# A change to a kernel

A Trainium2 kernel in raw Bass. Each change is traced through the code before it is run; then its result is given, and at the end why.

## The inputs

From the reference program:

~~~python
D_MODEL = 1024
BATCH = 1
SEQ = 128
DEPTH = 2
DEC_BATCH = 1
DEC_SEQ = 512
PAST_LEN = 128
GRID_W = 64
N_HEADS = 8
HEAD_DIM = 64
W_ATT = N_HEADS * HEAD_DIM
NA_ROWS = 8
NA_COLS = 16
NA_SPAN = 2 * NA_COLS
ROPE_BASE = 10000.0
Q_BLOCK = 128
W_CONV = 512
CONV_K = 31
W_POOL = 512
POOL_WINDOWS = (2, 4, 8, 16)
POOL_GROUP = W_POOL // len(POOL_WINDOWS)
W_SGU = 512
SGU_GROUPS = 4
SGU_GROUP_W = W_SGU // SGU_GROUPS
SGU_CHUNK = 128
N_BRANCH = 4
BRANCH_W = 512
N_EXPERTS = 16
EC_CAPACITY = 2
D_EXPERT = 1024
EPS = 1e-6
NEG_INF = -1e30
IN_SIZES = (W_ATT, W_ATT, W_ATT, 2 * W_CONV, W_POOL, W_SGU, W_SGU, N_BRANCH * D_MODEL)
D_IN = sum(IN_SIZES)
IN_SPLITS = tuple(int(s) for s in np.cumsum(IN_SIZES)[:-1])
kernel_name = "hybrid_diffusion_parallel_mixer_step"
_drawn_inputs = setup_inputs
def setup_inputs(seed: int = 0) -> dict:
    key = jax.random.key(seed)
    ks = iter(jax.random.split(key, 40))
    nrm = lambda shape, s: jax.random.normal(next(ks), shape, jnp.float32) * s
    D = D_MODEL
    return {
        'x_prompt': nrm((BATCH, SEQ, D), 1.0),
        'x_sample': nrm((DEC_BATCH, DEC_SEQ, D), 1.0),
        'cache_k': nrm((DEC_BATCH, DEPTH, N_HEADS, PAST_LEN, HEAD_DIM), 1.0),
        'cache_v': nrm((DEC_BATCH, DEPTH, N_HEADS, PAST_LEN, HEAD_DIM), 1.0),
        'c': nrm((DEC_BATCH, D), 1.0),
        'c_ctx': nrm((D,), 1.0),
        'w_ada': nrm((DEPTH, D, 6 * D), 0.5 * D ** -0.5),
        'b_ada': nrm((DEPTH, 6 * D), 0.02),
        'norm1_g': 1.0 + nrm((DEPTH, D), 0.02),
        'w_in': nrm((DEPTH, D, D_IN), D ** -0.5),
        'rpb': nrm((DEPTH, N_HEADS, 2 * NA_ROWS - 1, 2 * NA_COLS - 1), 0.1),
        'conv_w': nrm((DEPTH, CONV_K, W_CONV), CONV_K ** -0.5),
        'conv_b': nrm((DEPTH, W_CONV), 0.02),
        'conv_ln_g': 1.0 + nrm((DEPTH, W_CONV), 0.02),
        'conv_ln_b': nrm((DEPTH, W_CONV), 0.02),
        'pool_w': nrm((DEPTH, len(POOL_WINDOWS), POOL_GROUP, POOL_GROUP), POOL_GROUP ** -0.5),
        'pool_scale': 1.0 + nrm((DEPTH, W_POOL), 0.02),
        'sgu_ln_g': 1.0 + nrm((DEPTH, W_SGU), 0.02),
        'sgu_ln_b': nrm((DEPTH, W_SGU), 0.02),
        'sgu_w': nrm((DEPTH, SGU_GROUPS, SGU_CHUNK, SGU_CHUNK), SGU_CHUNK ** -0.5),
        'sgu_b': 1.0 + nrm((DEPTH, SGU_GROUPS, SGU_CHUNK), 0.02),
        'w_branch': nrm((DEPTH, N_BRANCH, BRANCH_W, D), BRANCH_W ** -0.5),
        'w_out': nrm((DEPTH, D, D), D ** -0.5),
        'norm2_g': 1.0 + nrm((DEPTH, D), 0.02),
        'w_router': nrm((DEPTH, D, N_EXPERTS), D ** -0.5),
        'w1': nrm((DEPTH, N_EXPERTS, D, D_EXPERT), D ** -0.5),
        'w3': nrm((DEPTH, N_EXPERTS, D, D_EXPERT), D ** -0.5),
        'w2': nrm((DEPTH, N_EXPERTS, D_EXPERT, D), D_EXPERT ** -0.5),
        'final_g': 1.0 + nrm((D,), 0.02),
    }
def setup_inputs(seed=0):
    import zlib
    import numpy as np
    out = dict(_drawn_inputs(seed))
    spreads = {}
    factors = {'cache_k': 3.915,
     'cache_v': 3.288,
     'norm1_g': 2.902,
     'rpb': 8.0,
     'conv_b': 7.116,
     'conv_ln_g': 8.0,
     'conv_ln_b': 21.395,
     'pool_scale': 8.0,
     'sgu_ln_g': 8.0,
     'sgu_ln_b': 8.0,
     'sgu_b': 8.0,
     'norm2_g': 6.863,
     'final_g': 7.448}
    for name, (base, spread) in spreads.items():
        noise = np.random.default_rng([zlib.crc32(name.encode()), seed]).standard_normal(out[name].shape)
        drawn = base * np.exp(spread * noise) if base else spread * noise
        out[name] = __import__('jax').numpy.asarray(drawn.astype(out[name].dtype))
    for name, factor in factors.items():
        out[name] = (out[name] * factor).astype(out[name].dtype)
    return out
~~~

## The kernel

This version passes the check below. Parts that the changes do not touch are left out, as marked.

~~~python
from contextlib import ExitStack
import numpy as np
import concourse.bass as bass
from concourse import mybir
F32 = mybir.dt.float32
U32 = mybir.dt.uint32
ALU = mybir.AluOpType
ACT = mybir.ActivationFunctionType
AX = mybir.AxisListType.X
P = 128
LAYERS = 2
D = 1024
KC = D // P
LAT, CTX = 512, 128
TOK = LAT + CTX
HALF = TOK // 2
TT = TOK // P
HEADS, HD = 8, 64
PAIRS = HEADS // 2
GRID_W, ROWS, COLS = 64, LAT // 64, 16
BW = 512
BC = BW // P
# ... lines 23 to 29 left out
NE = 16
CAPL, CAPC = 2 * LAT // NE, 2 * CTX // NE
CAP = CAPL + CAPC
HALVES = 2 * NE
EPS = 1e-6
NEG = -1e30
SLOTS = 3
# ... lines 37 to 53 left out
TILE_AT = [{_t: _n for _n, _t in enumerate(_tiles)} for _tiles in TILES]
# ... lines 55 to 64 left out
EXP_BLOCKS = 6
FIRST_BLOCKS, LOOP_BLOCKS, LAST_BLOCKS = 4, 3 * (HALVES - 2), 2
STAGES = 4
MIX_AT, EXP_AT, _at = [], [], 0
for _l in range(LAYERS):
    MIX_AT.append(_at)
    _at += len(MIX_ORDER[_l]) + (len(NEXT_ADA) if _l == 0 else 0)
    EXP_AT.append(_at)
    _at += EXP_BLOCKS * NE
BLOCK_AT = [{_b: MIX_AT[_l] + _n for _n, _b in enumerate(MIX_ORDER[_l])} for _l in range(LAYERS)]
for _n, _b in enumerate(NEXT_ADA):
    BLOCK_AT[1][_b] = EXP_AT[0] - len(NEXT_ADA) + _n
def tile_count(phase, m):
    return sum(name != "ada" for name, _ in TILES[0][:TILE_AT[0][phase, m] + 1])
def staged_before(l, n):
# ... lines 80 to 85 stand in the diff
SQ_AT, ADD_AT, NORM_AT = {}, {}, {}
_sq = _add = _norm = 0
# ... lines 88 to 94 stand in the diff
PER_LAYER = dict(
    x_stored=16, x_back=16, params_in=16, cache_in=32, ffn_zeroed=32, pads_zero=1,
    tile_done=33, conv_sig=8, conv_in=8, pool_in=8, u_ready=4, zv_ready=5, q_in=8, k_in=8, v_in=8,
    conv_summed=1, conv_mean=1, conv_centred=8, conv_var=1, conv_norm=6, conv_ready=4,
    pool_d=4, poolw_done=4, pool_ready=8, sgu_norm=5, sgu_mixed=4, sgu_ready=4, turned=8, roped=8,
    v_turned=5, v_tok=5, prob_pad=1, bias_built=24,
    s_done=20, s_ready=40, p_exp=40, p_norm=40, p_turned=40, pt_ready=40, o_done=20, o_ready=8,
    gate_done=32, gate_sig=64, br_done=32, br_used=32, out_done=8, x_mixed=16,
# ... lines 103 to 109 stand in the diff
        out[name] = at
        at += n
    return out, at
PAR, NPAR = _layout([("b_ada", 48), ("g1", KC), ("g2", KC), ("conv_b", BC), ("conv_g", BC),
                     ("conv_beta", BC), ("pool_scale", BC), ("conv_w", BC * TAPS), ("router", KC * NE),
                     ("pool_w", BW), ("sgu_w", BW), ("sgu_g", BW), ("sgu_beta", BW), ("sgu_b", BW)])
CON, NCON = _layout([("cos", LAT), ("sin", LAT), ("ident", P), ("ones", P), ("perm", P),
# ... lines 117 to 121 left out
def step_kernel(nc, a):
    with ExitStack() as ctx:
        def sb(name, n):
            return ctx.enter_context(nc.sbuf_tensor(name, [P, n], F32))
        def sem(name):
            return ctx.enter_context(nc.semaphore(name))
        ring = sb("ring", SLOTS * 4096)
# ... lines 129 to 131 left out
        region_b = sb("region_b", 3 * BC * TOK + BC * 656)
        region_r = sb("region_r", 7168)
# ... lines 134 to 136 left out
        sig = sb("sig", 2 * TOK)
        rstd = sb("rstd", 656)
# ... lines 139 to 142 left out
        PS = [ctx.enter_context(nc.psum_tensor(f"ps{i}", [P, 2, 512], F32)) for i in range(4)]
# ... lines 144 to 149 left out
        ones, ident, perm = con("ones", P), con("ident", P), con("perm", P)
        cosT, sinT = con("cos", LAT), con("sin", LAT)
        mod3 = mod[:, :].rearrange("p (c g) -> p c g", g=2)
        msc = mscale[:, :].rearrange("p (n k g) -> p n k g", n=2, g=2)
        sq2 = sq[:, :].rearrange("p (b t) -> p b t", b=2)
# ... lines 155 to 183 left out
        gv = region_x[:, 2560:5120].rearrange("p (t c) -> p t c", t=TT)
        mixed = region_x[:, 1920:2560]
        nmax, rsum, rinv = small[:, 0:2], small[:, 2:4], small[:, 4:6]
        stats6 = small[:, 8:38].rearrange("p (t s) -> p t s", t=TT)
        stats2 = small[:, 38:48].rearrange("p (t s) -> p t s", t=TT)
        vroot = small[:, 48:53]
        merged = region_x[:, :].rearrange("p (k t) -> p k t", k=KC)
        h_tok = region_x[:, :].rearrange("p (t d) -> p t d", t=TT)
        ffn_tok = h_tok
        xs_half = [region_b[0:CAP, b * 512:(b + 1) * 512] for b in range(2)]
        xs_first, xs_rows = region_b[0:CAP, 0:D], region_r[0:CAP, 640:640 + D]
        y_tok = region_b[0:CAP, D:2 * D]
        affT = region_r[0:NE, 1664:2304]
        stage = [region_b[:, 2048:6144], region_b[:, 6144:10240], hT[:, 0:4096], region_x[:, 0:4096]]
        xs = region_r[:, 0:KC * CAP].rearrange("p (k c) -> p k c", k=KC)
        HC = 4 * CAP
        sil = [region_r[:, 3200 + b * HC:3200 + (b + 1) * HC] for b in range(2)]
        xs_next = region_r[:, 3840:3840 + KC * CAP]
        act = region_r[:, 4608:4608 + KC * CAP].rearrange("p (f c) -> p f c", f=KC)
        yT = region_r[:, 5632:5632 + HC].rearrange("p (k c) -> p k c", k=4)
        logit_row = region_r[:, 2560:3200].rearrange("p (b t) -> p b t", b=2)
        affW = region_r[0:NE, 640:1280]
        best = region_r[0:NE, 1280:1280 + CAP]
        best_at = region_r[0:NE, 1408:1408 + CAP]
        aff = rstd[:, 0:80].rearrange("p (t e) -> p t e", t=TT)
        best_raw = region_r[0:NE, 1536:1536 + CAP].bitcast(U32)
# ... lines 210 to 221 stand in the diff
            squared square_used norm_sum var_ready root_ready xr_ready h_ready hc_ready ada_rows ada_row_in ada_turned ada_part_in ada_half mod_sum mod_ready
            tile_done conv_sig conv_in pool_in u_ready zv_ready q_in k_in v_in
            pads_zero conv_summed conv_mean conv_centred conv_var conv_norm conv_ready
            pool_d poolw_done pool_ready sgu_norm sgu_mixed sgu_ready turned roped
            v_turned v_tok prob_pad bias_built
            s_done s_ready p_exp p_norm p_turned pt_ready o_done o_ready
            gate_done gate_sig br_done br_used out_done x_mixed
# ... lines 229 to 235 stand in the diff
            n = {}
            def inc(ins, name=own, by=1):
                n[name] = n.get(name, 0) + by
                ins.then_inc(S[name], by)
                return n[name]
            def link(ins, name=own):
                eng.wait_ge(S[name], inc(ins, name))
            return link, inc
        def needs(eng, l):
            def need(name, n):
                eng.wait_ge(S[name], l * PER_LAYER[name] + n)
            return need
        @block.sync
        def _(sp):
            def load(n, src):
                s = n % SLOTS
                sp.wait_ge(slot_used[s], first_in_slot(n) + 1)
                sp.dma_start(ring[:, s * 4096:(s + 1) * 4096], src).then_inc(slot_loaded[s], 16)
            sp.dma_start(region_m[:, :], a["x0"]).then_inc(start_in, 16)
# ... lines 255 to 263 stand in the diff
                        return a["w_first"][l, n]
                    n -= FIRST_BLOCKS
                    return a["w_exp"][l, n // 3, n % 3] if n < LOOP_BLOCKS else a["w_last"][l, n - LOOP_BLOCKS]
                def load_stage(n):
                    if n >= SLOTS + STAGES:
                        before = EXP_AT[l] + n - STAGES
                        sp.wait_ge(slot_loaded[before % SLOTS], 16 * (first_in_slot(before) + 1))
                    at = (n - SLOTS) % STAGES
                    sp.dma_start(stage[at], expert_block(n)).then_inc(stage_in[at], 16)
# ... lines 273 to 275 left out
                load_stage(SLOTS)
                load_stage(SLOTS + 1)
                if l == 0:
                    for n, b in enumerate(NEXT_ADA):
                        load(BLOCK_AT[1][b], a["w_ada"][n])
                for n in range(SLOTS):
                    load(EXP_AT[l] + n, expert_block(n))
                need("h2_turned", TT)
                load_stage(SLOTS + 2)
# ... lines 285 to 290 stand in the diff
            sp.wait_ge(stored, 16 * KC)
            sp.wait_ge(kv_stored, 2 * 16 * LAYERS)
        @block.tensor
        def _(pe):
# ... lines 295 to 300 left out
            def weights(n, turns=0):
                s = n % SLOTS
                pe.wait_ge(slot_loaded[s], 16 * (first_in_slot(n) + 1 + turns))
                return ring[:, s * 4096:(s + 1) * 4096].rearrange("p (k n) -> p k n", k=KC)
            def read(n):
                pending.append(n % SLOTS)
            def columns(split):
                return ((0, 0, HALF), (1, HALF, TOK)) if split == "half" else ((0, 0, LAT), (1, LAT, TOK))
            def over_partitions(ps, total, ranges, done):
                for b, t0, t1 in ranges:
# ... lines 311 to 318 stand in the diff
            def layer(l):
                need = needs(pe, l)
                block_at = BLOCK_AT[l]
                tile = [0]
                def evacuated(name, m):
# ... lines 324 to 326 left out
                    signal, each = {"pool": ("pool_in", 2), "u": ("u_ready", 1), "v": ("zv_ready", 1), "q": ("q_in", 2),
                                    "k": ("k_in", 2), "val": ("v_in", 2)}[name]
                    return signal, each * (m + 1)
# ... lines 330 to 339 left out
                def project(w, m, split):
# ... lines 341 to 403 left out
                pe.wait_ge(S["square_used"], ADD_AT["conv", l] + BC - 1)
# ... lines 405 to 458 left out
                def scores(u):
# ... lines 460 to 467 left out
                    rows = [slice(hb * HD, (hb + 1) * HD) for hb in range(2)]
# ... lines 469 to 489 left out
                def weigh_values(u):
# ... lines 491 to 497 left out
                    for i, (_, n, src) in enumerate(chunks):
                        for hb in range(2):
                            rows, cols = slice(hb * HD, (hb + 1) * HD), slice((2 * m + hb) * HD, (2 * m + hb + 1) * HD)
# ... lines 501 to 521 left out
                for o, n in enumerate(GATE_ORDER):
                    base = block_at["gate", 2 * n]
                    split = "group" if n == 1 else "half"
# ... lines 525 to 611 left out
                last.then_inc(S["logit_turned"], 1)
# ... lines 613 to 626 left out
                pe.transpose(PS[3][0:CAP, 0, NE:2 * NE], best_at, ident[0:NE, 0:NE]).then_inc(S["best_turned"], 1)
# ... lines 628 to 634 left out
                def turn_rows(g, b=0):
                    if type(g) is int and g < 2:
                        pe.wait_ge(rows_in[0], l * (8 * NE) + 16)
# ... lines 638 to 643 left out
                def turn_y(j):
# ... lines 645 to 649 left out
                    last.then_inc(S["y_turned"], 1)
                def expert_block(n, turns, ps, moving, done):
                    w = weights(EXP_AT[l] + n, turns)
                    for m in range(4):
                        for k in range(KC):
                            for at in range(0, P, WCOLS):
                                z = (m, k, at) == (3, KC - 1, P - WCOLS)
                                ins = (pe.matmul if z else mm)(
                                    ps[at:at + WCOLS, m * CAP:(m + 1) * CAP],
# ... lines 659 to 661 left out
                    read(EXP_AT[l] + n)
                def expert_half(i, n, turns, second):
# ... lines 664 to 667 left out
                    if type(i) is not int or i:
                        need("xs_parked", i)
                    turn_rows(i + 2)
                    if type(i) is not int or i:
                        need("b_used", i)
                    expert_block(n + 1, turns, b_ps, xs, "b_done")
                    if second:
                        turn_y(i - 3)
                        need("act_ready", i - 1)
                        expert_block(n + 2, turns, y_ps, act, "y_done")
                turn_rows(0, 0)
                turn_rows(1, 1)
                expert_half(0, 0, 0, False)
# ... lines 681 to 701 stand in the diff
            for l in range(LAYERS):
                layer(l)
        @block.scalar
        def _(sc):
            sc.dma_start(cond[:, :], a["cond"]).then_inc(cond_in, 16)
            sc.dma_start(consts[:, :], a["consts"]).then_inc(start_in, 16)
            sc.wait_ge(cond_in, 16)
# ... lines 709 to 717 stand in the diff
                sc.activation(ap, ap, ACT.Sqrt).then_inc(S["root_ready"], 1)
            def modulate(l, norm):
                at = KC * NORM_AT["mix" if norm else "in", l]
                sc.wait_ge(S["mod_ready"], 2 * l + norm + 1)
                for k in range(KC):
                    sc.wait_ge(S["xr_ready"], at + k + 1)
                    sc.activation(h[:, k, 0:LAT], h[:, k, 0:LAT], ACT.Identity, scale=msc[:, norm, k, 0:1],
                                  bias=mod3[:, 24 * norm + k, 0:1]).then_inc(S["h_ready"], 1)
# ... lines 726 to 734 left out
            def layer(l):
# ... lines 736 to 768 left out
                for c in range(BC):
# ... lines 770 to 772 left out
                    for b, t0, t1 in ((0, 0, LAT), (1, LAT, TOK)):
                        sc.activation(sig2[:, c % 2, t0:t1], ps[:, b, 0:t1 - t0], ACT.Sigmoid).then_inc(S["conv_sig"], 1)
# ... lines 775 to 803 left out
                sc.activation(rstd[:, 0:CLEN], rstd[:, 0:CLEN], ACT.Sqrt).then_inc(S["root_ready"], 1)
                def pool_out(g):
                    need("poolw_done", g + 1)
                    for b, t0, t1 in ((0, 0, LAT), (1, LAT, TOK)):
                        sc.activation(br_pool[:, g, t0:t1], PS[3][:, b, 0:t1 - t0], ACT.Copy,
                                      scale=par("pool_scale", BC)[:, g:g + 1]).then_inc(S["pool_ready"], 1)
                def by_group(phase, m, dst, ctx_dst, scale, name):
                    ps = tile_of(phase, m)
                    sc.activation(group_major(dst), in_rows(ps[:, 0, :]), ACT.Copy, scale=scale).then_inc(S[name], 1)
# ... lines 813 to 815 left out
                for m in range(PAIRS):
                    by_group("q", m, qs[:, m, 0:LAT], qs[:, m, LAT:TOK], HD ** -0.5, "q_in")
                    if m == 1:
                        root(3 * l + 2, vroot)
                        for c in range(BC):
                            need("conv_norm", 2 + c + 1)
                            sc.activation(br_conv[:, c, 0:CLEN], br_conv[:, c, 0:CLEN], ACT.Silu,
                                          scale=par("conv_g", BC)[:, c:c + 1],
                                          bias=par("conv_beta", BC)[:, c:c + 1]).then_inc(S["conv_ready"], 1)
# ... lines 825 to 837 left out
                def copy_turned(u, hb):
# ... lines 839 to 842 left out
                    if hb == 0:
                        sc.activation(sig[:, TOK:TOK + n * P], PS[2][:, 1, 0:n * P], ACT.Copy).then_inc(S["pt_ready"], 1)
# ... lines 845 to 891 left out
                sc.activation(logit_row, PS[3][:, :, 0:HALF], ACT.Copy).then_inc(S["logit_rows"], 1)
# ... lines 893 to 898 left out
                sc.activation(affT[:, 0:LAT], PS[2][0:NE, 0, :], ACT.Copy).then_inc(S["aff_copied"], 1)
                sc.activation(affT[:, LAT:TOK], PS[2][0:NE, 1, 0:CTX], ACT.Copy).then_inc(S["aff_copied"], 1)
                def h_rows_out(t):
# ... lines 902 to 905 left out
                    sc.dma_start(a["h_tok"][t * P:(t + 1) * P, :], h_tok[:, t, :]).then_inc(S["h2_stored"], 16)
# ... lines 907 to 916 left out
                h_rows_out(4)
                if l + 1 < LAYERS:
# ... lines 919 to 929 stand in the diff
                sc.sem_inc(S["y_scaled"], 2)
                for i in range(HALVES):
# ... lines 932 to 937 left out
                    n = (blocks_of(i)[2] or 0) + SLOTS
                    if SLOTS < n < EXP_BLOCKS * NE:
                        at, slot = (n - SLOTS) % STAGES, (EXP_AT[l] + n) % SLOTS
                        sc.wait_ge(stage_in[at], 16 * (staged_before(l, n) + 1))
                        sc.wait_ge(slot_used[slot], first_in_slot(EXP_AT[l] + n) + 1)
                        sc.activation(ring[:, slot * 4096:(slot + 1) * 4096], stage[at], ACT.Copy)\
# ... lines 944 to 956 stand in the diff
                layer(l)
        @block.vector
        def _(v):
            link, inc = linker(v, "dve_step")
            def add_square(key, k, n):
                v.wait_ge(S["squared"], SQ_AT[key] + k + 1)
                link(v.tensor_tensor(rstd[:, 0:n], rstd[:, 0:n], sq2[:, k % 2, 0:n], ALU.add), "square_used")
            def inverse_root(key, roots):
                v.wait_ge(S["norm_sum"], NORM_AT[key] + 1)
                inc(v.tensor_scalar(rstd[:, 0:TOK].rearrange("p (b t) -> p b t", b=2), PS[2][:, :, 0:HALF],
                                    1.0 / D, EPS, ALU.mult, ALU.add), "var_ready")
                v.wait_ge(S["root_ready"], roots)
                link(v.reciprocal(rstd[:, 0:TOK], rstd[:, 0:TOK]))
            def normalise(key, roots):
                inverse_root(key, roots)
                for k in range(KC):
                    v.tensor_tensor(h[:, k, :], x[:, k, :], rstd[:, 0:TOK], ALU.mult).then_inc(S["xr_ready"], 1)
            def modulation(l, norm, g, raw):
                n0, n1 = (0, 4 * ADA_EARLY[l]) if norm == 0 else (4 * ADA_EARLY[l], 48)
                v.wait_ge(S["mod_sum"], ADA_BLOCKS * l + n1 // 4)
                link(v.tensor_tensor(mod3[:, n0:n1, :], raw[:, n0:n1, :],
                                     par("b_ada", 48)[:, n0:n1].unsqueeze(2).broadcast_to([P, n1 - n0, 2]), ALU.add))
                link(v.scalar_tensor_tensor(msc[:, norm], mod3[:, 24 * norm + 8:24 * norm + 16, :], 1.0,
                                            par(g, KC).unsqueeze(2).broadcast_to([P, KC, 2]), ALU.add, ALU.mult),
                     "mod_ready")
            def layer(l):
                need = needs(v, l)
                if l == 0:
                    for k in range(1, KC):
                        add_square(("in", 0), k, TOK)
                    normalise(("in", 0), 1)
                    need("params_in", 16)
                    modulation(0, 0, "g1", mod3)
                need("pads_zero", 1)
                def conv_input(c):
                    need("conv_sig", 2 * (c + 1))
                    tile = (f"conv{c // 2}", 2 * (c % 2) + 1)
# ... lines 994 to 997 left out
                    v.tensor_tensor(yp[:, 2 * CPAD + LAT:2 * CPAD + TOK], ps[:, 1, 0:CTX], sig2[:, c % 2, LAT:TOK],
                                    ALU.mult).then_inc(S["conv_in"], 1)
# ... lines 1000 to 1013 left out
                for c in range(BC):
                    for b, t0, t1 in ((0, 0, LAT), (1, CCTX, CLEN)):
                        v.scalar_tensor_tensor(br_conv[:, c, t0:t1], PS[3][:, b, 0:t1 - t0], -1.0 / BW,
                                               br_conv[:, c, t0:t1], ALU.mult, ALU.add).then_inc(S["conv_centred"], 1)
# ... lines 1018 to 1081 left out
                def normed(u, hb):
# ... lines 1083 to 1085 left out
                    v.tensor_scalar(prob[:, hb, lo:448], prob[:, hb, lo:448], rinv[:, hb:hb + 1], None,
                                    ALU.mult).then_inc(S["p_norm"], 1)
# ... lines 1088 to 1109 left out
                for o, n in enumerate(GATE_ORDER):
                    for m in range(KC):
# ... lines 1112 to 1116 left out
                        dst = merged[:, m, :] if o == 0 else gate
# ... lines 1118 to 1134 left out
                for m in range(KC):
# ... lines 1136 to 1138 left out
                    if m >= 2:
                        add_square(("mix", l), m - 1, TOK)
                add_square(("mix", l), KC - 1, TOK)
                normalise(("mix", l), 4 * l + 4)
                need("logit_turned", 1)
                v.wait_ge(S["xr_ready"], KC * NORM_AT["mix", l] + KC)
                by_grp = PS[2][:, :, :].rearrange("p b n -> p (b n)")[:, 0:TOK]\
                    .rearrange("p (t g s) -> p t s g", t=TT, g=4)[:, :, 0:NE, :]
                link(v.tensor_reduce(aff, by_grp, AX, ALU.add))
                link(v.tensor_reduce(rt_max, aff, AX, ALU.max))
                link(v.tensor_tensor(aff, aff, rt_max.unsqueeze(2).broadcast_to([P, TT, NE]), ALU.subtract), "logit_sub")
                need("aff_exp", 1)
                link(v.tensor_reduce(rt_sum, aff, AX, ALU.add))
                link(v.reciprocal(rt_sum, rt_sum))
                link(v.tensor_tensor(aff, aff, rt_sum.unsqueeze(2).broadcast_to([P, TT, NE]), ALU.mult), "aff_ready")
                need("aff_copied", 2)
                link(v.tensor_copy(affW, affT))
                for c0, t0, t1, cap in ((0, 0, LAT, CAPL), (CAPL, LAT, TOK, CAPC)):
                    for c in range(c0, c0 + cap, 8):
                        link(v.max(best[:, c:c + 8], affW[:, t0:t1]))
                        link(v.max_index(best_raw[:, c:c + 8], best[:, c:c + 8], affW[:, t0:t1]))
                        if c + 8 < c0 + cap:
                            link(v.match_replace(affW[:, t0:t1], best[:, c:c + 8], affW[:, t0:t1], -1.0))
                link(v.tensor_copy(best_at[:, 0:CAPL], best_raw[:, 0:CAPL]))
                link(v.tensor_scalar(best_at[:, CAPL:CAP], best_raw[:, CAPL:CAP], float(LAT), None, ALU.add), "best_found")
                need("best_turned", 1)
                for half in range(2):
# ... lines 1166 to 1171 stand in the diff
                    need("y_done", j + 1)
                    need("y_turned", j + 1)
                    v.tensor_copy(flat(yT), PS[1][:, 0, 0:HC]).then_inc(S["y_copied"], 1)
                def to_ring(m):
                    n = m + SLOTS
                    if n >= EXP_BLOCKS * NE:
                        return
                    at, slot = (n - SLOTS) % STAGES, (EXP_AT[l] + n) % SLOTS
                    v.wait_ge(stage_in[at], 16 * (staged_before(l, n) + 1))
                    v.wait_ge(slot_used[slot], first_in_slot(EXP_AT[l] + n) + 1)
                    v.tensor_copy(ring[:, slot * 4096:(slot + 1) * 4096], stage[at]).then_inc(slot_loaded[slot], 16)
                v.sem_inc(S["y_copied"], 1)
# ... lines 1184 to 1186 left out
                for i in range(HALVES):
                    e, half = divmod(i, 2)
                    need("rows_turned", i + 3)
# ... lines 1190 to 1195 stand in the diff
                        inc(v.tensor_tensor(sil[0], PS[0][:, 1, 0:HC], sil[0], ALU.mult), "b_used")
                    elif e < NE - 1:
                        need("xs_parked", i + 1)
                        v.tensor_copy(flat(xs), xs_next).then_inc(S["xs_ready"], 2)
                    to_ring(w3)
                    if e:
                        copy_y(i - 2)
# ... lines 1203 to 1221 stand in the diff
            for l in range(LAYERS):
                layer(l)
            inverse_root(("in", LAYERS), 4 * LAYERS + 1)
            for k in range(KC):
                v.scalar_tensor_tensor(h[:, k, :], x[:, k, :], con("final_g", KC)[:, k:k + 1], rstd[:, 0:TOK],
                                       ALU.mult, ALU.mult).then_inc(out_ready, 1)
        @block.gpsimd
        def _(g):
            g.wait_ge(start_in, 16 * 2)
            link, inc = linker(g, "pool_step")
            def ada_sum(l, n, raw):
                g.wait_ge(S["ada_part_in"], ADA_BLOCKS * l + n + 1)
                link(g.tensor_tensor(ada_part[:, :, 0:2, :], ada_part[:, :, 0:2, :], ada_part[:, :, 2:4, :], ALU.add),
                     "ada_half")
                g.tensor_tensor(raw[:, 4 * n:4 * n + 4, :], ada_part[:, :, 0, :], ada_part[:, :, 1, :],
                                ALU.add).then_inc(S["mod_sum"], 1)
            def modulate_context(l, norm):
                at = KC * NORM_AT["mix" if norm else "in", l]
                g.wait_ge(S["mod_ready"], 2 * l + norm + 1)
                for k in range(KC):
                    g.wait_ge(S["xr_ready"], at + k + 1)
                    g.tensor_scalar(h[:, k, LAT:TOK], h[:, k, LAT:TOK], msc[:, norm, k, 1:2],
                                    mod3[:, 24 * norm + k, 1:2], ALU.mult, ALU.add).then_inc(S["hc_ready"], 1)
# ... lines 1245 to 1253 stand in the diff
                first = ADA_EARLY[l] + 2
                early = sums.index(ADA_EARLY[l])
                for n in sums[:early]:
                    ada_sum(l, n, mod3)
                modulate_context(l, 0)
                for n in sums[early:sums.index(first)]:
                    ada_sum(l, n, mod3)
                for c in range(BC):
                    w = 2 << c
                    if c == 1:
                        ada_sum(l, first, mod3)
# ... lines 1265 to 1267 left out
                    for d in range(c + 1):
                        dst = (psum_a, psum_b)[d % 2]
                        width -= 1 << d
                        link(g.tensor_tensor(dst[:, 0:width], src[:, 0:width], src[:, 1 << d:(1 << d) + width], ALU.add))
                        src = dst
                    off = PPAD - w // 2
                    edge = con("edge", 64)[:, c * 16:(c + 1) * 16]
                    for t0, n in ((0, LAT), (PCTX - PPAD, CTX)):
                        for e, at in enumerate((off + t0, off + t0 + n - 8)):
                            link(g.tensor_tensor(src[:, at:at + 8], src[:, at:at + 8], edge[:, e * 8:(e + 1) * 8], ALU.mult))
# ... lines 1278 to 1286 left out
                for head in range(HEADS):
# ... lines 1288 to 1293 left out
                    for var in range(3):
                        at = WIDE // 3 - 8 * var
                        g.tensor_tensor(
                            bias_m[:, head % 2, var, :].rearrange("p (g r j) -> p g r j", g=4, r=ROWS),
                            bias_w[:, :, at:at + 32].rearrange("p r (g j) -> p g r j", g=4),
                            mask[:, var, :].rearrange("p (g j) -> p g j", g=4).unsqueeze(2).broadcast_to([P, 4, ROWS, 8]),
                            ALU.add).then_inc(S["bias_built"], 1)
# ... lines 1301 to 1308 left out
                need("h2_stored", 16 * TT)
# ... lines 1310 to 1316 left out
                def split_rows(n):
                    e = min(n, HALVES - 1) // 2
                    g.wait_ge(rows_in[e % 2], l * (8 * NE) + 16 * (e // 2 + 1))
                    need("rows_turned", n if n > 2 else 1)
# ... lines 1321 to 1327 stand in the diff
                                                 out_offset=bass.IndirectOffsetOnAxis(ap=slot_row[:, e:e + 1], axis=0))\
                                .then_inc(rows_added[0], 16)
                        return
                    need("y_scaled", j + 3)
                    g.indirect_dma_start(out=a["ffn_rows"], in_=y_tok[:, half * 512:(half + 1) * 512], in_offset=None,
                                         compute_op=ALU.add,
                                         out_offset=bass.IndirectOffsetOnAxis(ap=slot_half[:, j:j + 1], axis=0))\
                        .then_inc(rows_added[half], 16)
# ... lines 1336 to 1338 left out
                for i in range(HALVES):
                    n = i + 3
                    if n < HALVES + 2:
                        split_rows(n)
                        if n % 2 and n // 2 + 1 < NE:
# ... lines 1344 to 1351 stand in the diff
    return min(max(cb * COLS - COLS // 2, 0), GRID_W - 2 * COLS)
def attention_units():
# ... lines 1354 to 1362 left out
def _constants():
    half, nf = HD // 2, HD // 4
    inv = (1.0 / (10000.0 ** (np.arange(nf) / nf))).astype(np.float32)
    tok = np.arange(LAT).reshape(ROWS, 8, 8).transpose(1, 0, 2).reshape(-1)
    out = np.zeros((P, NCON), np.float32)
    cos, sin = np.zeros((HD, LAT), np.float32), np.zeros((HD, LAT), np.float32)
    perm = np.zeros((P, P), np.float32)
    for part, pos in ((0, tok // GRID_W), (1, tok % GRID_W)):
        ang = (pos[:, None].astype(np.float32) * inv[None, :]).astype(np.float32)
        for s in range(2):
            rows = slice(part * half + s * nf, part * half + (s + 1) * nf)
            cos[rows] = np.cos(ang).T
            sin[rows] = np.sin(ang).T * (1 if s else -1)
# ... lines 1376 to 1380 left out
    for var, cb in enumerate((0, 1, 3)):
        col = cb * COLS + qcol
        start = np.clip(col - COLS // 2, 0, GRID_W - COLS)
        key = span_start(cb) + np.arange(32)
# ... lines 1385 to 1405 left out
def kernel(**inputs):
# ... lines 1407 to 1409 left out
    L = LAYERS
    tokens = np.concatenate([i["x_sample"][0], i["x_prompt"][0]], 0)
    w_in = i["w_in"]
    conv = w_in[:, :, 1536:2560].reshape(L, D, 2, BC, P)[:, :, ::-1].transpose(0, 1, 3, 2, 4).reshape(L, D, 1024)
# ... lines 1414 to 1432 left out
    w_exp = w_exp[:, 2:HALVES]
    params = np.zeros((L, P, NPAR), np.float32)
    row = lambda v: np.broadcast_to(v.reshape(L, 1, -1), (L, P, v[0].size))
    for name, value in (
# ... lines 1437 to 1439 left out
            ("conv_w", i["conv_w"].reshape(L, TAPS, BC, P).transpose(0, 3, 2, 1).reshape(L, P, -1)),
            ("router", i["w_router"].reshape(L, KC, P, NE).transpose(0, 2, 1, 3).reshape(L, P, -1)),
# ... lines 1442 to 1447 left out
    wide = np.zeros((L, HEADS, 15, 31 + 2 * 24), np.float32)
    wide[..., 24:55] = i["rpb"]
    q = np.arange(P)
    qrow, qcol = (q // 8) % 8, (q // 64) * 8 + q % 8
    at_row = np.arange(ROWS)[None, :] - qrow[:, None] + 7
    at_col = np.arange(WIDE)[None, :] - 16 - qcol[:, None] + 15 + 24
    bias = wide[:, :, at_row[:, :, None], at_col[:, None, :]]
    arrays = {
        "x0": tokens.T.reshape(KC, P, TOK).transpose(1, 0, 2).reshape(P, -1),
        "cond": np.concatenate([np.stack([i["c"][0], i["c_ctx"]], -1).reshape(KC, P, 2).transpose(1, 0, 2)
# ... lines 1458 to 1463 stand in the diff
    arrays = {k: np.ascontiguousarray(v) for k, v in arrays.items()}
    nc = bacc.Bacc("TRN2", target_bir_lowering=False, num_devices=1)
    a = {k: nc.dram_tensor(f"in_{k}", v.shape, F32, kind="ExternalInput").ap() for k, v in arrays.items()}
    a["x_store"] = nc.dram_tensor("x_store", (P, KC * TOK), F32, kind="Internal").ap()
    a["h_rows"] = nc.dram_tensor("h_rows", (2 * TOK, D // 2), F32, kind="Internal").ap()
    a["h_tok"] = a["h_rows"].rearrange("(t b) d -> t (b d)", b=2)
    a["ffn_rows"] = nc.dram_tensor("ffn_rows", (2 * TOK, D // 2), F32, kind="Internal").ap()
    a["ffn_tok"] = a["ffn_rows"].rearrange("(t b) d -> t (b d)", b=2)
    a["ffn"] = a["ffn_rows"].rearrange("(t p b) d -> p t (b d)", p=P, b=2)
    for name, shape in (("y", (P, KC, TOK)), ("new_k", (L, P, PAIRS, CTX)), ("new_v", (L, CTX, BW))):
        a[name] = nc.dram_tensor(f"out_{name}", shape, F32, kind="ExternalOutput").ap()
# ... lines 1475 to 1479 left out
    return (np.ascontiguousarray(y[LAT:][None]), np.ascontiguousarray(y[:LAT][None]),
            np.ascontiguousarray(new_k), np.ascontiguousarray(new_v))
~~~

## The check

Each version is built for the chip and then run in the instruction-level simulator with its race detector on. The run must end, and the outputs must be finite and agree with the reference within bounds. A version can fail by a data race, a semaphore race, a deadlock, NaN or inf, wrong values, a read of memory that it has not written, or a refusal by the build. The simulator fills memory that was never written with NaN and refuses most reads of bytes that still belong to an earlier tile.

## Change 1, to the kernel above

~~~diff
--- before.py
+++ after.py
@@ -80,6 +80,7 @@
     return l * -(-(EXP_BLOCKS * NE - SLOTS - (n - SLOTS) % STAGES) // STAGES) + (n - SLOTS) // STAGES
 def blocks_of(i):
     return [2 * i, 2 * i + 1, None] if i < 2 else [FIRST_BLOCKS + 3 * (i - 2) + b for b in range(3)]
+TAIL = [("A", k) for k in range(4)] + [("B", k) for k in range(4)] + [("AB", k) for k in range(4, KC)]
 def first_in_slot(n):
     return n // SLOTS
 SQUARES = [("in", 0), ("conv", 0), ("mix", 0), ("in", 1), ("conv", 1), ("mix", 1), ("in", 2)]
@@ -88,7 +89,7 @@
 for _key in SQUARES:
     SQ_AT[_key], ADD_AT[_key] = _sq, _add
     _sq += BC if _key[0] == "conv" else KC
-    _add += (BC if _key[0] == "conv" else KC) - 1
+    _add += 3 if _key[0] == "conv" or _key[0] == "in" and _key[1] else KC - 1
     if _key[0] != "conv":
         NORM_AT[_key] = _norm
         _norm += 1
@@ -103,7 +104,7 @@
     logits=1, logit_rows=1, logit_turned=1, logit_sub=1, aff_exp=1, aff_ready=1, aff_turned=1, aff_copied=2,
     best_found=1, best_turned=1, slot_ready=1, h2_turned=5, h2_tok=5, h2_stored=80,
     rows_turned=34, rows_split=32, xs_parked=32, xs_ready=32, a_done=32, b_done=32, b_used=32, sil_ready=32, act_ready=32,
-    y_done=32, y_copied=33, y_turned=33, y_scaled=34, ffn_in0=16, ffn_in1=16, ffn_turned=8, ffn_added=16)
+    y_done=32, y_copied=33, y_turned=33, y_scaled=34, ffn_in0=16, ffn_in1=16, ffn_turned=12, ffn_added=24, half_added=3)
 def _layout(parts):
     at, out = 0, {}
     for name, n in parts:
@@ -210,12 +211,16 @@
         slot_gate = rstd[0:CAP, 80:80 + NE]
         slot_half = rstd[0:CAP, 112:112 + 2 * NE].bitcast(U32)
         slot_row = rstd[0:CAP, 144:144 + NE].bitcast(U32)
+        last_at = rstd[0:CAP, 160:161]
+        token_no, place = region_r[0:CAP, 2560:3200], region_r[0:CAP, 1664:2304]
+        half_sum = sig[:, TOK:2 * TOK]
         rt_max, rt_sum = small[:, 56:61], small[:, 61:66]
         slot_loaded = [sem(f"slot_loaded{i}") for i in range(SLOTS)]
         slot_used = [sem(f"slot_used{i}") for i in range(SLOTS)]
         stage_in = [sem(f"stage_in{i}") for i in range(STAGES)]
         start_in, cond_in, cond_ready = sem("start_in"), sem("cond_in"), sem("cond_ready")
         stored, kv_stored, bias_in = sem("stored"), sem("kv_stored"), sem("bias_in")
+        place_in, place_ready = sem("place_in"), sem("place_ready")
         rows_in, rows_added = [sem("rows_in0"), sem("rows_in1")], [sem("rows_added0"), sem("rows_added1")]
         out_ready = sem("out_ready")
         names = """x_stored x_back params_in cache_in ffn_zeroed dve_step pool_step
@@ -229,7 +234,7 @@
             logits logit_rows logit_turned logit_sub aff_exp aff_ready aff_turned aff_copied
             best_found best_turned slot_ready h2_turned h2_tok h2_stored
             rows_turned rows_split xs_parked xs_ready a_done b_done b_used sil_ready act_ready
-            y_done y_copied y_turned y_scaled ffn_in0 ffn_in1 ffn_turned ffn_added""".split()
+            y_done y_copied y_turned y_scaled ffn_in0 ffn_in1 ffn_turned ffn_added half_added""".split()
         S = {n: sem(n) for n in names}
         block = ctx.enter_context(nc.Block())
         def linker(eng, own):
@@ -255,9 +260,6 @@
             for slot in range(SLOTS):
                 sp.sem_inc(slot_used[slot], 1)
             for l in range(LAYERS):
-                if l:
-                    for half in range(2):
-                        sp.wait_ge(S[f"ffn_in{half}"], 16 * l)
                 need = needs(sp, l)
                 def expert_block(n):
                     if n < FIRST_BLOCKS:
@@ -285,6 +287,12 @@
                 need("h2_stored", 16 * TT)
                 for n in range(SLOTS + 3, EXP_BLOCKS * NE):
                     load_stage(n)
+                last = EXP_AT[l] + EXP_BLOCKS * NE - 2
+                sp.wait_ge(slot_loaded[last % SLOTS], 16 * (first_in_slot(last) + 1))
+                for half, each in enumerate((16 * (NE - 1), 16)):
+                    sp.wait_ge(rows_added[half], (l + 1) * each)
+                    sp.dma_start(ffn_tok[:, :, half * 512:(half + 1) * 512], a["ffn"][:, :, half * 512:(half + 1) * 512])\
+                        .then_inc(S[f"ffn_in{half}"], 16)
             for k in range(KC):
                 sp.wait_ge(out_ready, k + 1)
                 sp.dma_start(a["y"][:, k, :], h[:, k, :]).then_inc(stored, 16)
@@ -311,8 +319,17 @@
                     last = (pe.matmul if b else mm)(ps[:, b, 0:t1 - t0], ones, total[:, t0:t1], start=True, stop=True)
                 last.then_inc(done, 1)
             def norm_sum(key):
-                pe.wait_ge(S["square_used"], ADD_AT[key] + KC - 1)
-                over_partitions(PS[2], rstd, columns("half"), S["norm_sum"])
+                if key[0] == "mix" or key[1] == 0:
+                    pe.wait_ge(S["square_used"], ADD_AT[key] + KC - 1)
+                    over_partitions(PS[2], rstd, columns("half"), S["norm_sum"])
+                    return
+                pe.wait_ge(S["half_added"], 3 * key[1])
+                for b, t0, t1 in columns("half"):
+                    pe.matmul(PS[2][:, b, 0:t1 - t0], ones, rstd[:, t0:t1], start=True, stop=False)
+                pe.wait_ge(S["square_used"], ADD_AT[key] + 3)
+                for b, t0, t1 in columns("half"):
+                    last = pe.matmul(PS[2][:, b, 0:t1 - t0], ones, half_sum[:, t0:t1], start=False, stop=True)
+                last.then_inc(S["norm_sum"], 1)
             def h_chunk(where, l, k):
                 pe.wait_ge(S["h_ready"], KC * NORM_AT[where, l] + k + 1)
                 pe.wait_ge(S["hc_ready"], KC * NORM_AT[where, l] + k + 1)
@@ -681,21 +698,38 @@
                 expert_half(1, 2, 0, False)
                 with pe.Fori(2, HALVES) as i:
                     expert_half(i, FIRST_BLOCKS, i - 2, True)
+                def tail(step):
+                    kind, k = TAIL[step]
+                    ps = PS[step % 2 * 2]
+                    if step >= 2:
+                        need("ffn_added", 2 * (step - 1))
+                    elif step:
+                        need("xs_parked", HALVES)
+                    else:
+                        need("b_used", HALVES)
+                    if "B" in kind:
+                        need("y_scaled", HALVES + 1 + k // 4)
+                        chunk = y_tok[:, k * P:(k + 1) * P]
+                        pe.wait_ge(place_ready, l + 1)
+                        for b, t0, t1 in columns("group"):
+                            last = pe.matmul(ps[:, b, 0:t1 - t0], chunk, place[:, t0:t1], start=True, stop=kind == "B")
+                    if "A" in kind:
+                        need(f"ffn_in{k // 4}", 16)
+                        for t in range(TT):
+                            out, rows = ps[:, t // 4, (t % 4) * P:(t % 4 + 1) * P], ffn_tok[:, t, k * P:(k + 1) * P]
+                            last = pe.transpose(out, rows, ident) if kind == "A" else \
+                                pe.matmul(out, rows, ident, start=False, stop=t >= 3)
+                    last.then_inc(S["ffn_turned"], 1)
                 for b in range(LAST_BLOCKS):
+                    if b:
+                        for step in range(4):
+                            tail(step)
                     turn_y(HALVES - 3 + b)
                     need("act_ready", HALVES)
                     expert_block(FIRST_BLOCKS + LOOP_BLOCKS + b, 0, y_ps, act, "y_done")
                 turn_y(HALVES - 1)
-                need("xs_parked", HALVES)
-                for k in range(KC):
-                    if k % 4 == 0:
-                        need(f"ffn_in{k // 4}", 16)
-                    if k >= 2:
-                        need("ffn_added", 2 * (k - 1))
-                    for t in range(TT):
-                        last = pe.transpose(PS[k % 2][:, t // 4, (t % 4) * P:(t % 4 + 1) * P],
-                                            ffn_tok[:, t, k * P:(k + 1) * P], ident)
-                    last.then_inc(S["ffn_turned"], 1)
+                for step in range(4, len(TAIL)):
+                    tail(step)
                 assert not pending
                 norm_sum(("in", l + 1))
             pe.wait_ge(cond_ready, 1)
@@ -709,9 +743,12 @@
             sc.activation(cond[:, :], cond[:, :], ACT.Silu).then_inc(cond_ready, 1)
             sc.wait_ge(start_in, 16 * 2)
             def square(key, k, src, n):
-                if k >= 3:
-                    sc.wait_ge(S["square_used"], ADD_AT[key] + k - 2)
-                dst = sq2[:, k % 2, 0:n] if k else rstd[:, 0:n]
+                halves = key[0] == "in" and key[1]
+                if halves and k in (3, 5):
+                    sc.wait_ge(S["half_added"], 3 * (key[1] - 1) + (1 if k == 3 else 3))
+                elif k >= 7 if halves else k >= 3:
+                    sc.wait_ge(S["square_used"], ADD_AT[key] + (1 if halves else k - 2))
+                dst = half_sum[:, 0:n] if halves and k == 4 else sq2[:, k % 2, 0:n] if k else rstd[:, 0:n]
                 sc.activation(dst, src, ACT.Square).then_inc(S["squared"], 1)
             def root(var, ap):
                 sc.wait_ge(S["var_ready"], var)
@@ -919,11 +956,15 @@
                     for n in range(4, ADA_EARLY[1]):
                         ada_rows_in(l + 1, n, PS[1], ada_row_next)
                         ada_parts_in(l + 1, n, PS[1])
+                need("logit_turned", 1)
+                sc.dma_start(token_no, a["token_no"]).then_inc(place_in, 16)
                 def scale_y(j):
                     e, half = divmod(j, 2)
                     need("y_turned", j + 2)
-                    if e:
-                        sc.wait_ge(rows_added[0], l * (16 * NE) + 16 * e)
+                    if (e, half) == (NE - 1, 1):
+                        sc.wait_ge(rows_added[1], 16 * (l + 1))
+                    elif e:
+                        sc.wait_ge(rows_added[0], l * (16 * (NE - 1)) + 16 * e)
                     sc.activation(y_tok[:, half * 512:(half + 1) * 512], PS[3][0:CAP, 0, :], ACT.Copy,
                                   scale=slot_gate[:, e:e + 1]).then_inc(S["y_scaled"], 1)
                 need("slot_ready", 1)
@@ -944,13 +985,9 @@
                             .then_inc(slot_loaded[slot], 16)
                 for j in range(HALVES - 3, HALVES):
                     scale_y(j)
-                need("h2_stored", 16 * TT)
-                for half, each in enumerate((16 * NE, 16)):
-                    sc.wait_ge(rows_added[half], (l + 1) * each)
-                    sc.dma_start(ffn_tok[:, :, half * 512:(half + 1) * 512], a["ffn"][:, :, half * 512:(half + 1) * 512])\
-                        .then_inc(S[f"ffn_in{half}"], 16)
+                need("y_scaled", HALVES + 2)
                 for k in range(KC):
-                    need("ffn_added", 2 * (k + 1))
+                    need("ffn_added", 2 * (k + 5))
                     square(("in", l + 1), k, x[:, k, :], TOK)
                 root(3 * l + 4, rstd[:, 0:TOK])
             for l in range(LAYERS):
@@ -1166,6 +1203,7 @@
                     link(v.tensor_scalar(slot_half.rearrange("p (e b) -> p e b", b=2)[:, :, half],
                                          PS[3][0:CAP, 0, NE:2 * NE], 2.0, float(half), ALU.mult, ALU.add))
                 link(v.tensor_copy(slot_row, PS[3][0:CAP, 0, NE:2 * NE]))
+                v.tensor_copy(last_at, PS[3][0:CAP, 0, 2 * NE - 1:2 * NE])
                 link(v.tensor_copy(slot_gate, PS[3][0:CAP, 0, 0:NE]), "slot_ready")
                 flat = lambda t: t.rearrange("p k c -> p (k c)")
                 def copy_y(j):
@@ -1190,6 +1228,9 @@
                     v.tensor_copy(xs_next[:, half * HC:(half + 1) * HC], PS[2][:, 0, 0:HC]).then_inc(S["xs_parked"], 1)
                     w1, w3, w2 = blocks_of(i)
                     to_ring(w1)
+                    if i == 3:
+                        v.wait_ge(place_in, 16 * (l + 1))
+                        v.tensor_scalar(place, token_no, last_at, None, ALU.is_equal).then_inc(place_ready, 1)
                     need("b_done", i + 1)
                     need("sil_ready", i + 1)
                     if half == 0:
@@ -1203,19 +1244,23 @@
                     if half:
                         link(v.tensor_tensor(flat(act)[:, HC:2 * HC], PS[0][:, 1, 0:HC], sil[1], ALU.mult), "b_used")
                         v.tensor_copy(flat(act)[:, 0:HC], sil[0]).then_inc(S["act_ready"], 2)
-                for j in range(HALVES - 2, HALVES):
-                    copy_y(j)
-                for k in range(KC):
-                    need("ffn_turned", k + 1)
+                copy_y(HALVES - 2)
+                def add_later_square(k):
+                    v.wait_ge(S["squared"], SQ_AT["in", l + 1] + k + 1)
+                    link(v.tensor_tensor(half_sum, half_sum, sq2[:, k % 2, 0:TOK], ALU.add), "square_used")
+                for step, (kind, k) in enumerate(TAIL):
+                    need("ffn_turned", step + 1)
                     for g, (b, t0, t1) in enumerate(((0, 0, LAT), (1, LAT, TOK))):
-                        link(v.scalar_tensor_tensor(x[:, k, t0:t1], PS[k % 2][:, b, 0:t1 - t0], mod3[:, 40 + k, g:g + 1],
-                                                    x[:, k, t0:t1], ALU.mult, ALU.add), "ffn_added")
-                    if k >= 2:
-                        add_square(("in", l + 1), k - 1, TOK)
+                        link(v.scalar_tensor_tensor(x[:, k, t0:t1], PS[step % 2 * 2][:, b, 0:t1 - t0],
+                                                    mod3[:, 40 + k, g:g + 1], x[:, k, t0:t1], ALU.mult, ALU.add), "ffn_added")
+                    if step == 3:
+                        copy_y(HALVES - 1)
+                    if k >= 6:
+                        add_later_square(k - 1)
                 if l + 1 < LAYERS:
                     v.wait_ge(S["params_in"], 16 * (l + 2))
                     modulation(l + 1, 0, "g1", mod_next)
-                add_square(("in", l + 1), KC - 1, TOK)
+                add_later_square(KC - 1)
                 if l + 1 < LAYERS:
                     normalise(("in", l + 1), 4 * l + 5)
             v.wait_ge(start_in, 16 * 2)
@@ -1245,9 +1290,7 @@
             def layer(l):
                 need = needs(g, l)
                 if l:
-                    g.wait_ge(S["y_turned"], l * PER_LAYER["y_turned"])
-                    for half, each in enumerate((16 * NE, 16)):
-                        g.wait_ge(rows_added[half], l * each)
+                    g.wait_ge(S["ffn_turned"], l * PER_LAYER["ffn_turned"])
                 link(g.memset(ypad, 0.0))
                 g.memset(zp, 0.0).then_inc(S["pads_zero"], 1)
                 sums = list(range(0 if l == 0 else ADA_EARLY[l], ADA_BLOCKS))
@@ -1321,7 +1364,7 @@
                     g.tensor_copy(xs_half[0], xs_rows[:, n % 2 * 512:(n % 2 + 1) * 512]).then_inc(S["rows_split"], 1)
                 def add_rows(j):
                     e, half = divmod(j, 2)
-                    if e < NE - 1:
+                    if e < NE - 2:
                         if half:
                             need("y_scaled", j + 3)
                             g.indirect_dma_start(out=a["ffn_tok"], in_=y_tok, in_offset=None, compute_op=ALU.add,
@@ -1344,8 +1387,10 @@
                             fetch_rows(n // 2 + 1)
                     if i >= 3:
                         add_rows(i - 3)
-                for j in range(HALVES - 3, HALVES):
-                    add_rows(j)
+                add_rows(HALVES - 3)
+                for k in range(1, 4):
+                    g.wait_ge(S["squared"], SQ_AT["in", l + 1] + k + 1)
+                    link(g.tensor_tensor(rstd[:, 0:TOK], rstd[:, 0:TOK], sq2[:, k % 2, 0:TOK], ALU.add), "half_added")
             for l in range(LAYERS):
                 layer(l)
 def span_start(cb):
@@ -1458,6 +1503,7 @@
                                 .reshape(P, -1), np.zeros((P, 30), np.float32)], 1),
         "consts": consts, "params": params, "bias": bias,
         "w_mix0": w_mix[0], "w_mix1": w_mix[1], "w_ada": w_ada, "w_exp": w_exp, "w_first": w_first, "w_last": w_last,
+        "token_no": np.broadcast_to(np.arange(TOK, dtype=np.float32), (CAP, TOK)),
         "ck": i["cache_k"][0].reshape(L, PAIRS, 2, P, HD).transpose(0, 2, 4, 1, 3).reshape(L, P, PAIRS, P),
         "cv": i["cache_v"][0].transpose(0, 2, 1, 3).reshape(L, P, BW),
     }
~~~

### Trace

1. The hunks in order.
   - `TAIL` has 12 steps: A0–A3 are steps 0–3, B0–B3 are steps 4–7, AB4–AB7 are steps 8–11. `ADD_AT` counts 3 for `("in", 1)` and `("in", 2)`.
   - `PER_LAYER`: `ffn_turned=12`, `ffn_added=24`, `half_added=3`.
   - New views: `last_at` (rstd column 160), `token_no` and `place` (region_r), `half_sum` (second half of `sig`). New semaphores: `place_in`, `place_ready`, `half_added`.
   - Sync: drops the wait on `ffn_in` at layer start; now issues the `ffn_tok` loads after block 94 is in the ring.
   - Tensor: `norm_sum` is split over `rstd` and `half_sum`; `tail(step)` uses `PS[step % 2 * 2]`.
   - Scalar: new waits in `square`; `token_no` load; `scale_y` waits; squares wait for `2 * (k + 5)`.
   - Vector: copy to `last_at`; `place` built at `i == 3`; new tail loop and `add_later_square`.
   - GpSimd: start wait on `ffn_turned`; `add_rows` for `e < NE - 2`, last call 29; three adds into `rstd`.
   - Host: array `token_no`.

2. Square counts. The DVE adds happen at `k >= 6` with `k - 1`, giving 5 and 6, and then `KC - 1`, giving 7. That is 3, equal to `_add += 3`. GpSimd adds k = 1, 2, 3, giving `half_added` 3 per layer. Key `("in", 0)` gives `halves` 0 and keeps the old path with 7 adds. Counts close.

3. Are the `sq2` buffers overwritten too early?
   - Square 1 writes half 1, square 2 half 0. Square 3 writes half 1 after `half_added` 1, so add 1 has read it.
   - Square 4 goes to `half_sum`. Square 5 writes half 1 after `half_added` 3, which also covers add 2's read of half 0 for square 6.
   - Square 7 takes the branch `k >= 7 if halves` and waits for `ADD_AT + 1`, the add of square 5. Closed.

4. Scatter counts with CAP = 80. `add_rows` sends whole rows for experts 0..13 (14 on `rows_added[0]`); j = 28 adds the 15th and j = 29 gives one on `rows_added[1]`. `16 * (NE - 1)` = 240 and 16 match. `scale_y(30)` waits for 240 (+240l), so the reads of `y_tok` half 0 are over; `scale_y(31)` waits for `rows_added[1]`. Expert 15 is left to `place`. Closed.

5. `place`. `last_at` copies column `2 * NE - 1`, the turned index row of expert 15, with context rows already offset by LAT.
   - `token_no` lies over `logit_row` (2560:3200) and loads after `logit_turned`. `place` (1664:2304) lies over `affT`, whose copy to `affW` precedes it on DVE; `xs_rows` ends at 1664 and `sil` starts at 3200.
   - DVE waits for `place_in` and PE for `place_ready`.
   - `last_at` is read only after the linked `slot_gate` copy has completed behind it on DVE's strict FIFO queue.
   - Square 0 overwrites `rstd` after `ffn_added` 10, hence after B0, which waited for `place_ready`, and after `scale_y(31)` has waited for `rows_added[1]`. So the offset tables are finished too.
   Left-out lines define `ada_row_next`, whose place cannot be checked. The shown overlaps close.

6. The load of `ffn_tok`. It overlaps `stage[3]`, `region_x[:, 0:4096]`. Block 94 has (94 − 3) % 4 = 3, the last user of that buffer; block 95 uses buffer 0. Sync waits for block 94's `slot_loaded`, so the copy out has finished. `h2_stored` was waited for earlier on the same queue. Closed.

7. Can the tail deadlock? PE, b = 0: `turn_y(29)` and block 94. Then steps 0–3 need `ffn_in0`, whose last scatter j = 28 needs `scale_y(28)`, whose turn came in the last loop trip. DVE does `copy_y(30)`, four steps, then `copy_y(31)`. PE's `turn_y(30)` follows step 3 and depends on `copy_y(30)` only as far as printed lines show. Steps 4–7 need `y_scaled` 33, from `scale_y(30)`, whose turn has been issued; steps 8–11 need 34, from `scale_y(31)`. `ffn_in1` needs `scale_y(29)`, earlier still. No cycle appears.

8. PSUM in the tail. Even steps use `PS[0]`, odd ones `PS[2]`. Step 0 waits for `b_used` 32, step 1 for `xs_parked` 32, and step s >= 2 for `ffn_added` 2(s − 1), meaning both reads of step s − 2. Step 2 waits for 2, step 7 for 12, step 11 for 20. `PS[1]` and `PS[3]` stay with the last expert. In AB, the placing matmul starts each bank with `stop=kind == "B"` false, and the identity matmuls accumulate with `start=False`. Operands are SBUF fp32 and each b is one 2 KiB bank. Reuse inside the tail closes.

9. What follows step 11 on PE? Its buffer is `PS[11 % 2 * 2]` = `PS[2]`, and DVE reads `PS[2][:, 0, 0:512]` and `PS[2][:, 1, 0:128]` after `ffn_turned` 12. The next PE work is `norm_sum(("in", l + 1))`: `pe.wait_ge(S["half_added"], 3 * key[1])` and then `pe.matmul(PS[2][:, b, 0:t1 - t0], ones, rstd[:, t0:t1], start=True, stop=False)`. That writes columns 0:320 of both banks of the same `PS[2]`. Does `half_added` 3 imply that DVE has read step 11?

10. Following it back: the third GpSimd add waits for `SQ_AT + 4`, ACT's square 3. That square waits for `need("ffn_added", 2 * (k + 5))` with k = 3, so 16, which is steps 0–7. Square 3 also waits for `half_added` 1, from square 1 (`ffn_added` 12). Nothing in this chain reaches step 11, whose reads give `ffn_added` 23 and 24. PE's own latest wait, before step 11, is `ffn_added` 20, which covers steps 0–9. So the start matmul has no order against DVE's reads of step 11.

11. Does a later wait save it? `pe.wait_ge(S["square_used"], ADD_AT[key] + 3)` does follow DVE's step 11, but it stands after the first pair of matmuls. Before this change `norm_sum` waited for all seven squares and the final reads used `PS[k % 2]`, so `PS[2]` was not involved. Here GpSimd's sum can be ready by the time PE has finished step 11, since it depends only on step 7 while PE still performs four AB steps. The matmul would then replace step 11's data in the bank while DVE reads it. The Trainium skill's PSUM page says two engines on one bank and quadrant must be held apart by a semaphore and that the hardware does not arbitrate. The order is missing whatever the timing.

12. Remaining places. The `rstd` reads by PE follow `half_added` 3; the `half_sum` reads follow the third DVE add. In the next layer GpSimd waits for `ffn_turned` 12l before the pad memsets, so PE's reads of `y_tok` and `ffn_tok` are past. No earlier fault shows in layer 0.

13. Weighing: counts, scatters, placement and stage reuse close. The first fault is at the end of layer 0: PE's opening `norm_sum` matmul into `PS[2]` against DVE's read of tail step 11 in `PS[2]`, ordered by no printed wait. A detector of unordered accesses should report it; wrong values would be only the consequence. The forecast is a data race.

Verdict before the run: it fails with a data race (chance of passing: 6 in 100).

### Result

The version failed with a data race.

~~~text
PsumBankConflict: PSUM bank conflict (core 0): DVE READ(ps2) and the earlier PE WRITE(ps2) both use PSUM bank 4, partitions 0-31, and nothing orders them: the earlier instruction is PE instruction #8513 and engine DVE is only synchronized with PE instructions through #8512.
Prior Instruction I-3814 :  PE Matmult wait:S[half_added]>=3 out=[dt.float32@ps2_set:[[1024, 128], [1, 320]]] in=[dt.float32@rstd_set:[[656, 128], [1, 320]], dt.float32@consts_set+1152:[[1576, 128], [1, 128]]] start_tensor_calc=True stop_tensor_calc=False tile_size=(128, 128) tile_position=(0, 0) 
Current Instruction I-10555 : DVE TensorScalarPtr wait:S[ffn_turned]>=12 out=[dt.float32@region_m_set+4480:[[5120, 128], [1, 512]]] in=[dt.float32@ps2_set:[[1024, 128], [1, 512]], dt.float32@mod_set+94:[[96, 128], [1, 1]], dt.float32@region_m_set+4480:[[5120, 128], [1, 512]]] op0=AluOpType.mult reverse0=False op1=AluOpType.add reverse1=False apply_transpose=False is_tensor_scalar_addr=False is_scalar_tensor_tensor=True is_tensor_tensor_scan=False negate_second_output=False  update:S[ffn_added]++1
~~~

## Trying a fix

Steps 9 to 11 found it: PE #8513 is the opening `norm_sum` matmul on `half_added` 3; I-10555 is DVE's first read of step 11 (`ffn_turned` 12, k = 7). Through #8512 is step 11 itself. PE must wait for all 24 `ffn_added` counts per finished layer.

~~~diff
--- before.py
+++ after.py
@@ -325,4 +325,5 @@
                     return
                 pe.wait_ge(S["half_added"], 3 * key[1])
+                pe.wait_ge(S["ffn_added"], PER_LAYER["ffn_added"] * key[1])
                 for b, t0, t1 in columns("half"):
                     pe.matmul(PS[2][:, b, 0:t1 - t0], ones, rstd[:, t0:t1], start=True, stop=False)
~~~

Counts 24 and 48 come after both DVE reads of step 11 in layers 0 and 1, and cover `PS[0]` too. DVE needs only PE's earlier `ffn_turned` 12 and squares that ask for at most `ffn_added` 20 before its last read, so no cycle arises. Split sums and placement stay. The remaining risk lies in layer 1, which may hide another fault, likely around sync's removed `ffn_in` wait, whose following lines are partly left out. Chance of passing: 77 in 100.

The patched version passed the check.

The run confirms that nothing the check detects remains in either layer; the patched version was not run on a chip. The wait cures the fault. It gives up the overlap of the first pair of `norm_sum` matmuls with DVE's reads of the last tail step, but keeps the split sums and the placement. The forecast's layer 1 risk rested on left-out lines, and the run showed no such fault.

## Why change 1 failed

The deciding rule is on the Trainium skill's PSUM page: accesses by two engines to one bank and quadrant must be ordered by a semaphore. Before the change the single `square_used` wait covered DVE's last add, which came after all the final reads, and those reads used `PS[0]` and `PS[1]`.

On a chip the fault does harm when the accesses meet: the page reports `PSUM_COLLISION` and wrong reads (not run). It also does harm when the matmul replaces step 11's data before DVE reads it.

The trace in hindsight. Steps 9 and 10 decided it and hold. Step 11 placed the `square_used` wait correctly, after the first matmuls; its "all seven squares" is a loose count, since the old wait was for seven adds, while there are eight squares and the first starts `rstd`.

Step 5 left the place of `ada_row_next` open and step 7 leaned on the unprinted body of `turn_y`. The patched version passes with those lines unchanged, which supports both under the simulator only.

To carry over. When a change lets PSUM writes start after a different wait, as here where a sum is split, trace that wait back to the last accesses by other engines to the banks and quadrants they write, especially if the same change alters which banks the preceding loop ends on.
